# A change to a kernel

A Trainium2 kernel in raw Bass for eight cores. Each change is traced through the code before it is run; then its result is given, and at the end why.

## The inputs

From the reference program:

~~~python
D_MODEL = 1024
BATCH = 2
SEQ = 8192
DEPTH = 1
GLA_HEADS = 4
GLA_DK = 128
GLA_DV = 256
GLA_RANK = 16
GLA_TAU = 16.0
GLA_CHUNK = 64
GLA_QK = GLA_HEADS * GLA_DK
GLA_V = GLA_HEADS * GLA_DV
SGU_GROUPS = 8
SGU_CH = D_MODEL // SGU_GROUPS
SGU_W = SGU_GROUPS * SGU_CH
SGU_CHUNK = 128
PEER_HEADS = 8
PEER_NKEYS = 128
PEER_NEXP = PEER_NKEYS * PEER_NKEYS
PEER_DQ = 256
PEER_TOPK = 16
PEER_BLOCK = 128
EPS = 1e-6
IN_SIZES = (GLA_QK, GLA_QK, GLA_V, GLA_V, GLA_RANK, SGU_W, SGU_W, D_MODEL, D_MODEL)
IN_WIDTH = sum(IN_SIZES)
IN_SPLITS = [int(s) for s in np.cumsum(IN_SIZES)[:-1]]
def setup_inputs(seed: int = 0) -> dict:
    key = jax.random.key(seed)
    ks = jax.random.split(key, 24)
    f32 = jnp.float32
    L, D = DEPTH, D_MODEL
    def nrm(k, shape, scale):
        return jax.random.normal(k, shape, f32) * scale
    return {
        'x': nrm(ks[0], (BATCH, SEQ, D), 1.0),
        'c': nrm(ks[1], (BATCH, D), 1.0),
        'w_ada': nrm(ks[2], (L, D, 6 * D), 0.5 * D ** -0.5),
        'b_ada': nrm(ks[3], (L, 6 * D), 0.02),
        'norm1_w': 1.0 + nrm(ks[4], (L, D), 0.02),
        'w_in': nrm(ks[5], (L, D, IN_WIDTH), D ** -0.5),
        'w_alpha_up': nrm(ks[6], (L, GLA_RANK, GLA_QK), GLA_RANK ** -0.5),
        'b_alpha': nrm(ks[7], (L, GLA_QK), 0.1),
        'gla_norm_w': 1.0 + nrm(ks[8], (L, GLA_V), 0.02),
        'sgu_ln_w': 1.0 + nrm(ks[9], (L, SGU_W), 0.02),
        'sgu_ln_b': nrm(ks[10], (L, SGU_W), 0.02),
        'sgu_w': nrm(ks[11], (L, SGU_GROUPS, SGU_CHUNK, SGU_CHUNK), 0.5 * SGU_CHUNK ** -0.5),
        'sgu_b': 1.0 + nrm(ks[12], (L, SGU_GROUPS, SGU_CHUNK), 0.02),
        'w_out': nrm(ks[13], (L, D, D), D ** -0.5),
        'norm2_w': 1.0 + nrm(ks[14], (L, D), 0.02),
        'peer_w_q': nrm(ks[15], (L, D, PEER_HEADS * PEER_DQ), D ** -0.5),
        'peer_keys1': nrm(ks[16], (L, PEER_NKEYS, PEER_DQ // 2), (PEER_DQ // 2) ** -0.5),
        'peer_keys2': nrm(ks[17], (L, PEER_NKEYS, PEER_DQ // 2), (PEER_DQ // 2) ** -0.5),
        'peer_down': nrm(ks[18], (L, PEER_NEXP, D), D ** -0.5),
        'peer_up': nrm(ks[19], (L, PEER_NEXP, D), D ** -0.5),
        'final_norm_w': 1.0 + nrm(ks[20], (D,), 0.02),
    }
~~~

## The kernel

This version passes the check below. Parts that the changes do not touch are left out, as marked.

~~~python
import contextlib
import numpy as np
import concourse.bass as bass
import concourse.mybir as mybir
from concourse.bass_utils import run_bass_kernel_spmd
F32 = mybir.dt.float32
BF16 = mybir.dt.bfloat16
U32 = mybir.dt.uint32
AF = mybir.ActivationFunctionType
ALU = mybir.AluOpType
AX = mybir.AxisListType
EPS = 1e-6
NT = 16
D = 1024
IN_SIZES = (512, 512, 1024, 1024, 16, 1024, 1024, 1024, 1024)
IN_OFF = [int(v) for v in np.cumsum((0,) + IN_SIZES)]
OQ, OK_, OV, OR, OALR, OSU, OSV, OGA, OGB = IN_OFF[:9]
NPRE = 48
# ... lines 19 to 27 stand in the diff
class Mem:
    def __init__(self, nc, base=20608, limit=229376):
        self.nc = nc
# ... lines 31 to 33 left out
    def alloc(self, name, shape, dt):
        size = 1
        for s in shape[1:]:
            size *= s
        size *= {F32: 4, BF16: 2, U32: 4}[dt]
        size = (size + 63) // 64 * 64
        assert self.off + size <= self.limit, (name, self.off, size)
        self.n += 1
        t = self.nc.alloc_sbuf_tensor_at("%s_%d" % (name, self.n), list(shape), dt, offset=self.off)
        self.off += size
        return t
def build():
    nc = bass.Bass("TRN2", target_bir_lowering=False)
    M = Mem(nc)
    alloc = M.alloc
    def dram(name, shape, kind="ExternalInput", dt=F32):
        return nc.dram_tensor(name, list(shape), dt, kind=kind).ap()
# ... lines 51 to 66 left out
    k2T_d = dram("keys2T", [128, 128])
    downT_d = dram("downT", [128, 128, 8, 128])
    up_d = dram("up", [128, 128, D])
# ... lines 70 to 75 stand in the diff
    wq_v = wq_d.rearrange("(c p) e -> p c e", p=128)
    P01 = nc.alloc_psum_tensor("P01", [128, 1024], F32)
    P23 = nc.alloc_psum_tensor("P23", [128, 1024], F32)
    P45 = nc.alloc_psum_tensor("P45", [128, 1024], F32)
    P67 = nc.alloc_psum_tensor("P67", [128, 1024], F32)
    W0 = P01[:, :]; W1 = P23[:, :]; W2 = P67[:, :]
    W0a = P01[:, 0:512]; W0b = P01[:, 512:1024]
    W2a = P67[:, 0:512]; W2b = P67[:, 512:1024]
    PA = P45[:, 0:512]; PB = P45[:, 512:1024]
    PAb = PA.bitcast(BF16)
    W01 = [W0, W1]
    ident_f = alloc("ident_f", [128, 128], F32)
# ... lines 88 to 101 stand in the diff
    balpha_f = alloc("balpha_f", [1, 512], F32)
    lnwB = alloc("lnwB", [128, D], F32)
    lnbB = alloc("lnbB", [128, D], F32)
# ... lines 105 to 160 left out
    p1buf = [
        dict(xt=xt[:], xn=Fs[0][:], hT=hT[:], v=v_bf[:], alrT=alrT, bufE=bufE[:], lbuf=lbuf[:], ktail=ktail[:],
             dec=dec, ss=ss, rstd=rstd, Ww=P01[:, :], Wx=P23[:, :], Bc=P23[:, 0:512], Bd=P23[:, 512:1024]),
        dict(xt=Fs[1][:], xn=Fs[2][:], hT=vln[:].rearrange("p (c t) -> p c t", c=8), v=F3h[:, 0:512].bitcast(BF16),
             alrT=alrT1, bufE=F3h[:, 512:1024], lbuf=expnG[:], ktail=qd[:].rearrange("p h t -> p (h t)"),
# ... lines 166 to 172 stand in the diff
    idxT3 = [idx1T, idx2T, gT]
# ... lines 174 to 179 stand in the diff
    xt2b = [alloc("xt2_%d" % i, [128, D], F32) for i in range(2)]
    xn2b = [alloc("xn2_%d" % i, [128, D], F32) for i in range(2)]
    qTb = [alloc("qT_%d" % i, [128, 16, 128], BF16) for i in range(2)]
# ... lines 183 to 199 left out
    diag = alloc("diag", [128, 128], F32)
    ss2 = alloc("ss2", [128, 4], F32)
    rstd2 = alloc("rstd2", [128, 4], F32)
# ... lines 203 to 209 stand in the diff
    p1w = [alloc("p1w%d" % i, [128, SBT, 128], BF16) for i in range(2)]
# ... lines 211 to 219 stand in the diff
    with st:
        phase_done = sem("phase_done")
        def end_phase(e, n):
# ... lines 223 to 244 left out
        def sp_setup(e):
# ... lines 246 to 258 left out
            for hf in range(2):
                if hf:
                    e.wait_ge(woutg_done, 1)
                e.dma_start(out=wo_tmp[:], in_=wout_v[:, hf * 4:(hf + 1) * 4, :]).then_inc(d_wo, 16)
# ... lines 263 to 277 left out
        def pool_setup(e):
# ... lines 279 to 282 left out
            e.memset(neghalf[:], -0.5)
# ... lines 284 to 289 left out
        def dve_setup(e):
            e.wait_ge(cnst_pool, 3)
            e.tensor_copy(out=iota_b[:], in_=iota_f[:])
            e.tensor_single_scalar(out=ident_f[:], in_=tmpA[:], scalar=0.0, op=ALU.is_equal).then_inc(cnst_dve, 1)
# ... lines 294 to 297 left out
            e.tensor_scalar(out=tmpB[:], in0=iota_f[:], scalar1=64.0, scalar2=cj[:, 0:1],
                            op0=ALU.is_ge, op1=ALU.is_equal).then_inc(cnst_dve, 1)
            e.wait_ge(cnst_dve, 4)
            e.tensor_tensor(out=maskU[:], in0=maskS[:], in1=tmpB[:], op=ALU.mult).then_inc(cnst_dve, 1)
            e.wait_ge(cnst_dve, 5)
            e.tensor_scalar(out=Lm[:], in0=maskU[:], scalar1=-1.0 / 16.0, scalar2=None, op0=ALU.mult)
            e.tensor_tensor(out=Rm[:], in0=tmpB[:], in1=maskU[:], op=ALU.subtract).then_inc(cnst_dve, 1)
            e.wait_ge(cnst_dve, 6)
            e.tensor_scalar(out=Rm[:], in0=Rm[:], scalar1=-1.0 / 16.0, scalar2=None, op0=ALU.mult)
            e.wait_ge(sig_done, 1)
            e.tensor_tensor(out=sigc[:], in0=sigc[:], in1=cT[:], op=ALU.mult).then_inc(cnst_dve, 1)
# ... lines 309 to 311 left out
            e.tensor_tensor(out=WsT[:], in0=sgu_tmp[:], in1=maskS[:].unsqueeze(1).to_broadcast([128, 8, 128]), op=ALU.mult)
            for g in range(12):
                e.wait_ge(ada_mm, g + 1)
                e.wait_ge(d_bada[g % 2], 16 * (g // 2 + 1))
                e.tensor_tensor(out=modB[:, g * 512:(g + 1) * 512], in0=PA, in1=bb[g % 2][:], op=ALU.add).then_inc(modB_done, 1)
            for n, (dst, _) in enumerate(COLSRC):
                for ch in range(8):
                    e.wait_ge(colT_mm, 8 * n + ch + 1)
                    e.tensor_copy(out=cols[:, dst, ch:ch + 1], in_=PB[:, 0:1]).then_inc(cols_done, 1)
            e.wait_ge(cols_done, 40)
            e.wait_ge(d_small, 80)
            for di, ci in ((0, 0), (2, 1)):
                e.scalar_tensor_tensor(out=cols[:, di, :], in0=cols[:, di, :], scalar=1.0, in1=colv[:, ci, :], op0=ALU.add, op1=ALU.mult)
            e.wait_ge(modB_done, 12)
            for hf in range(2):
                e.wait_ge(d_wo, 16 * (hf + 1))
                e.tensor_tensor(out=woutg[:, hf * 4:(hf + 1) * 4, :], in0=wo_tmp[:],
                                in1=modB[:, 2 * D:3 * D].unsqueeze(1).to_broadcast([128, 4, D]), op=ALU.mult).then_inc(woutg_done, 1)
            end_phase(e, 1)
        def pe_setup(e):
# ... lines 332 to 341 left out
            for n, (_, off) in enumerate(COLSRC):
                for ch in range(8):
                    if 8 * n + ch:
                        e.wait_ge(cols_done, 8 * n + ch)
                    e.transpose(PB[:, 0:128], modB[:, off + ch * 128: off + (ch + 1) * 128], ident_f[:]).then_inc(colT_mm, 1)
# ... lines 347 to 372 left out
        d_cvt = sem("d_cvt")
# ... lines 374 to 389 left out
        def act_prefix(e):
            def s0(k, B):
# ... lines 392 to 395 left out
                e.activation(out=B["xn"], in_=B["xt"], func=AF.Square, accum_out=B["ss"][:, 0:1]).then_inc(p_sq, 1)
            def s1(k, B):
                e.wait_ge(p_rstd, k + 1)
                e.wait_ge(p_sq, k + 1)
                e.activation(out=B["xn"], in_=B["xt"], func=AF.Copy, scale=B["rstd"][:, 0:1]).then_inc(p_xn, 1)
# ... lines 401 to 408 left out
            def s3(k, B):
# ... lines 410 to 412 left out
                e.activation(out=B["alrT"][:], in_=B["Bd"][0:16, 0:128], func=AF.Copy).then_inc(p_alrT, 1)
# ... lines 414 to 434 left out
        def pool_prefix(e):
# ... lines 436 to 438 left out
            def s0(k, B):
# ... lines 440 to 442 left out
                e.tensor_scalar(out=B["ss"][:, 1:2], in0=B["ss"][:, 0:1], scalar1=1.0 / D, scalar2=EPS, op0=ALU.mult, op1=ALU.add).then_inc(p_var, 1)
# ... lines 444 to 446 left out
                e.tensor_tensor(out=B["rstd"][:, 0:1], in0=B["ss"][:, 1:2], in1=neghalf[:, 0:1], op=ALU.pow).then_inc(p_rstd, 1)
            def cvt(step):
                if step % 2 == 0 and step < 128:
                    g = step // 4
                    if step % 4 == 0:
                        e.dma_start(out=scr_down[:, g * 4:(g + 1) * 4, :, :], in_=downT_d[:, g * 4:(g + 1) * 4, :, :]).then_inc(d_cvt, 16)
                    else:
                        e.dma_start(out=scr_up[:, g * 4:(g + 1) * 4, :], in_=up_d[:, g * 4:(g + 1) * 4, :]).then_inc(d_cvt, 16)
            stages({0: s0}, cvt)
            end_phase(e, 2)
        def dve_prefix(e):
# ... lines 458 to 465 left out
            def s4(k, B):
# ... lines 467 to 469 left out
                e.tensor_scalar(out=B["v"], in0=B["Ww"], scalar1=flags[:, k // 16:k // 16 + 1], scalar2=None, op0=ALU.mult).then_inc(p_vsb, 1)
            def s6(k, B):
# ... lines 472 to 474 left out
                e.tensor_tensor(out=B["ktail"], in0=B["Bc"], in1=B["bufE"], op=ALU.mult).then_inc(p_kt, 1)
# ... lines 476 to 490 left out
        def pe_prefix(e):
# ... lines 492 to 518 left out
            def s5(k, B):
                e.wait_ge(p_e, k + 1)
                e.wait_ge(p_l, k + 1)
                e.matmul(B["Bd"], lhsT=Rm[:], rhs=B["lbuf"], start=True, stop=True).then_inc(p_R, 1)
# ... lines 523 to 588 left out
        def sp_mixer(e):
            for i in range(NT):
                if i:
                    e.wait_ge(m_x1, i)
                    e.dma_start(out=out_d[(i - 1) * 128:i * 128, :], in_=xt[:]).then_inc(m_out, 16)
                    e.wait_ge(m_out, 16 * i)
                e.dma_start(out=xt[:], in_=xown[i * 128:(i + 1) * 128, :]).then_inc(m_x, 16)
            e.wait_ge(m_x1, NT)
            e.dma_start(out=out_d[(NT - 1) * 128:NT * 128, :], in_=xt[:]).then_inc(m_out, 16)
            e.wait_ge(m_out, 16 * NT)
            end_phase(e, 3)
        def pe_proj(e, dst, wt, c0, n=512):
# ... lines 601 to 603 left out
        def pe_mixer(e):
            W0v = W0.rearrange("p (h v) -> p h v", h=4)
            W1v = W1.rearrange("p (h v) -> p h v", h=4)
            for i in range(NT):
# ... lines 608 to 615 left out
                pe_proj(e, PA, wk, 0).then_inc(p_k, 1)
                pe_proj(e, W2a, wsu, 0)
                pe_proj(e, W2b, wsu, 512).then_inc(m_su, 1)
# ... lines 619 to 628 left out
                pe_proj(e, W2b, wsv, 512).then_inc(m_sv, 1)
                e.wait_ge(p_l, NPRE + i + 1)
                e.matmul(W0b, lhsT=Rm[:], rhs=lbuf[:], start=True, stop=True).then_inc(p_R, 1)
# ... lines 632 to 647 left out
                pe_proj(e, W2b, wgb, 512).then_inc(m_gb, 1)
# ... lines 649 to 693 left out
        def act_mixer(e):
# ... lines 695 to 697 left out
            e.activation(out=Sb0[:], in_=S_f[:], func=AF.Copy).then_inc(m_Sb0, 1)
            for i in range(NT):
                e.wait_ge(m_x, 16 * (i + 1))
                e.activation(out=xn[:], in_=xt[:], func=AF.Square, accum_out=ss[:, 0:1]).then_inc(p_sq, 1)
# ... lines 702 to 707 left out
                e.activation(out=u_[:], in_=W2, func=AF.Gelu).then_inc(m_u, 1)
                e.wait_ge(p_alr, NPRE + i + 1)
                e.activation(out=alrT[:], in_=PB[0:16, 0:128], func=AF.Copy).then_inc(p_alrT, 1)
# ... lines 711 to 715 left out
                e.activation(out=gv_[:], in_=W2, func=AF.Gelu).then_inc(m_gv, 1)
# ... lines 717 to 721 left out
                e.activation(out=expnG[:], in_=PB, func=AF.Exp, scale=-1.0).then_inc(m_eG, 1)
                e.wait_ge(m_gb, i + 1)
                e.wait_ge(m_vln, i + 1)
                e.activation(out=gv_[:], in_=W2, func=AF.Sigmoid).then_inc(m_sgb, 1)
                e.wait_ge(m_S, 2 * i + 1)
                e.activation(out=Sb1[:], in_=S_f[:], func=AF.Copy).then_inc(m_Sb1, 1)
                e.wait_ge(m_o, i + 1)
                for h in range(4):
                    ins = e.activation(out=t1v[:, h, :], in_=W0v[:, h, :], func=AF.Square, accum_out=ss[:, 2 + h:3 + h])
                ins.then_inc(m_osq, 1)
                e.wait_ge(m_S, 2 * i + 2)
                e.activation(out=Sb0[:], in_=S_f[:], func=AF.Copy).then_inc(m_Sb0, 1)
# ... lines 734 to 739 left out
                e.activation(out=hT[:].rearrange("p c t -> p (c t)"), in_=PAb[:, 0:1024], func=AF.Copy).then_inc(m_mTs, 1)
            end_phase(e, 3)
        def dve_mixer(e):
# ... lines 743 to 748 left out
            for i in range(NT):
                e.wait_ge(p_sq, NPRE + i + 1)
                e.tensor_scalar(out=ss[:, 1:2], in0=ss[:, 0:1], scalar1=1.0 / D, scalar2=EPS, op0=ALU.mult, op1=ALU.add).then_inc(p_var, 1)
                e.wait_ge(p_rstd, NPRE + i + 1)
                e.tensor_scalar(out=xn[:], in0=xt[:], scalar1=rstd[:, 0:1], scalar2=None, op0=ALU.mult).then_inc(p_xn, 1)
                e.wait_ge(p_xT, NPRE + i + 1)
                for ch in range(4):
                    ins = e.tensor_scalar(out=hT[:, ch, :], in0=W0[:, ch * 128:(ch + 1) * 128],
                                          scalar1=cols[:, 0, ch:ch + 1], scalar2=cols[:, 1, ch:ch + 1], op0=ALU.mult, op1=ALU.add)
                ins.then_inc(p_hT_dve, 1)
                e.wait_ge(p_v, NPRE + i + 1)
                e.tensor_scalar(out=v_bf[:], in0=W1, scalar1=flags[:, 3:4], scalar2=None, op0=ALU.mult).then_inc(p_vsb, 1)
                e.wait_ge(p_eR, NPRE + i + 1)
                e.wait_ge(p_k, NPRE + i + 1)
                e.tensor_tensor(out=ktail[:], in0=PA, in1=bufE[:], op=ALU.mult).then_inc(p_kt, 1)
                e.wait_ge(m_gv, i + 1)
                for hf in range(2):
                    ins = e.bn_stats(out=bnst[:, hf, :], in_=gv_[:, hf * 512:(hf + 1) * 512])
# ... lines 767 to 770 left out
                e.tensor_scalar(out=ss[:, 6:7], in0=mv[:, 1:2], scalar1=EPS, scalar2=None, op0=ALU.add).then_inc(m_lvar, 1)
                e.wait_ge(m_qT, i + 1)
                e.wait_ge(m_eG, i + 1)
                e.scalar_tensor_tensor(out=qdf, in0=W0a, scalar=128.0 ** -0.5, in1=lbuf[:], op0=ALU.mult, op1=ALU.mult).then_inc(m_qd, 1)
                e.wait_ge(m_kT, i + 1)
                e.tensor_tensor(out=kif, in0=W0b, in1=expnG[:], op=ALU.mult).then_inc(m_ki, 1)
                e.wait_ge(m_lrstd, i + 1)
                e.tensor_scalar(out=gv_[:], in0=gv_[:], scalar1=mv[:, 0:1], scalar2=rstd[:, 6:7], op0=ALU.subtract, op1=ALU.mult).then_inc(m_gvn, 1)
                e.wait_ge(m_AT, i + 1)
                e.tensor_tensor(out=ATm[:], in0=PA.rearrange("p (h t) -> p h t", h=4),
                                in1=maskU[:].unsqueeze(1).to_broadcast([128, 4, 128]), op=ALU.mult).then_inc(m_ATm, 1)
                e.wait_ge(p_dec, NPRE + i + 1)
                e.wait_ge(m_Sb0, i + 1)
                for c in range(2):
# ... lines 785 to 788 left out
                    for h in range(4):
                        ins = e.scalar_tensor_tensor(out=S_f[:, h, :], in0=S_f[:, h, :], scalar=dec[:, h, c:c + 1], in1=W1v[:, h, :],
                                                     op0=ALU.mult, op1=ALU.add)
                    ins.then_inc(m_S, 1)
                e.wait_ge(m_osq, i + 1)
                e.tensor_scalar(out=ss[:, 2:6], in0=ss[:, 2:6], scalar1=1.0 / 256.0, scalar2=EPS, op0=ALU.mult, op1=ALU.add).then_inc(m_ovar, 1)
                e.wait_ge(m_sr, i + 1)
                e.tensor_tensor(out=t2_[:], in0=W1, in1=t2_[:], op=ALU.mult).then_inc(m_silu, 1)
                e.wait_ge(m_s, i + 1)
                for g in range(8):
                    ins = e.scalar_tensor_tensor(out=u_[:, g * 128:(g + 1) * 128], in0=W2[:, g * 128:(g + 1) * 128],
                                                 scalar=Bsgu[:, g:g + 1], in1=u_[:, g * 128:(g + 1) * 128], op0=ALU.add, op1=ALU.mult)
# ... lines 801 to 803 left out
                for h in range(4):
                    ins = e.scalar_tensor_tensor(out=t1v[:, h, :], in0=W0v[:, h, :], scalar=rstd[:, 2 + h:3 + h],
                                                 in1=t2v[:, h, :], op0=ALU.mult, op1=ALU.mult)
# ... lines 807 to 809 left out
                e.tensor_tensor(out=vln[:], in0=t1_[:], in1=u_[:], op=ALU.add).then_inc(m_mrg, 1)
                e.wait_ge(m_y, i + 1)
                e.tensor_tensor(out=xt[:], in0=W0, in1=xt[:], op=ALU.add).then_inc(m_x1, 1)
            end_phase(e, 3)
        def pool_mixer(e):
            e.memset(q0[:], 0.0)
            e.memset(q1[:], 0.0)
            for i in range(NT):
                e.wait_ge(p_var, NPRE + i + 1)
                e.tensor_tensor(out=rstd[:, 0:1], in0=ss[:, 1:2], in1=neghalf[:, 0:1], op=ALU.pow).then_inc(p_rstd, 1)
                e.wait_ge(m_lvar, i + 1)
                e.tensor_tensor(out=rstd[:, 6:7], in0=ss[:, 6:7], in1=neghalf[:, 0:1], op=ALU.pow).then_inc(m_lrstd, 1)
# ... lines 822 to 825 left out
                e.tensor_tensor(out=gv_[:], in0=gv_[:], in1=lnwB[:], op=ALU.mult).then_inc(m_lnw, 1)
                e.wait_ge(m_lnw, i + 1)
                e.tensor_tensor(out=vln[:], in0=gv_[:], in1=lnbB[:], op=ALU.add).then_inc(m_vln, 1)
                e.wait_ge(m_ovar, i + 1)
                e.tensor_tensor(out=rstd[:, 2:6], in0=ss[:, 2:6], in1=neghalf[:, 0:4], op=ALU.pow).then_inc(m_orstd, 1)
                e.wait_ge(m_silu, i + 1)
                e.tensor_tensor(out=t2_[:], in0=t2_[:], in1=gnwB[:], op=ALU.mult).then_inc(m_gn, 1)
                e.wait_ge(m_us, i + 1)
                e.wait_ge(m_sgb, i + 1)
                e.tensor_tensor(out=u_[:], in0=u_[:], in1=gv_[:], op=ALU.mult).then_inc(m_usg, 1)
                e.wait_ge(m_sga, i + 1)
                e.tensor_tensor(out=t1_[:], in0=t1_[:], in1=t2_[:], op=ALU.mult).then_inc(m_t1, 1)
# ... lines 838 to 840 left out
        r_diag = sem("r_diag")
        r_g2 = sem("r_g2")
        r_g2B = sem("r_g2B")
# ... lines 844 to 849 stand in the diff
        r_sc = sem("r_sc")
        r_dve = sem("r_dve")
        r_ts = sem("r_ts")
# ... lines 853 to 856 left out
        r_scfree = sem("r_scfree")
        def sp_route(e):
            for i in range(NT):
# ... lines 860 to 865 stand in the diff
                e.dma_start(out=wqb[:, ch, :], in_=wq_v[:, ch, :]).then_inc(r_wq, 16)
            e.dma_start(out=k1T[:], in_=k1T_d[:, :]).then_inc(r_wq, 16)
            e.dma_start(out=k2T[:], in_=k2T_d[:, :]).then_inc(r_wq, 16)
            for i in range(NT):
                p = i % 2
                e.wait_ge(p_sq, NPRE + NT + i + 1)
                e.tensor_scalar(out=ss2[:, 2 + p:3 + p], in0=ss2[:, p:p + 1], scalar1=1.0 / D, scalar2=EPS, op0=ALU.mult, op1=ALU.add).then_inc(p_var, 1)
                e.wait_ge(p_var, NPRE + NT + i + 1)
                if i >= 2:
                    e.wait_ge(p_xn, NPRE + NT + i - 1)
                e.tensor_tensor(out=rstd2[:, p:p + 1], in0=ss2[:, 2 + p:3 + p], in1=neghalf[:, 0:1], op=ALU.pow).then_inc(p_rstd, 1)
            end_phase(e, 4)
        def act_route(e):
            e.dma_start(out=finwB[:], in_=rowv_d[0:1, :].to_broadcast([128, D])).then_inc(r_fin, 16)
            for ch in range(8):
                e.wait_ge(r_g2, ch + 1)
                e.activation(out=gate2B[:, ch * 128:(ch + 1) * 128], in_=PA[:, 0:128], func=AF.Copy).then_inc(r_g2B, 1)
            def front(i):
                p = i % 2
                e.wait_ge(r_x[p], 16 * (i // 2 + 1))
                if i >= 2:
                    e.wait_ge(p_xT, NPRE + NT + i - 1)
                    e.wait_ge(p_var, NPRE + NT + i - 1)
                e.activation(out=xn2b[p][:], in_=xt2b[p][:], func=AF.Square, accum_out=ss2[:, p:p + 1]).then_inc(p_sq, 1)
                e.wait_ge(p_sq, NPRE + NT + i + 1)
# ... lines 891 to 898 stand in the diff
                scf = scb[p][:].rearrange("p b k -> p (b k)")
                if i >= 2:
                    e.wait_ge(r_s, 2 * (i - 1))
                for hf in range(2):
                    e.wait_ge(r_q, 2 * i + hf + 1)
                    e.activation(out=qTf[:, hf * 1024:(hf + 1) * 1024], in_=W01[hf], func=AF.Copy).then_inc(r_qs, 1)
                if i >= 2:
                    e.wait_ge(r_scfree, i - 1)
                for hf in range(2):
                    e.wait_ge(r_s, 2 * i + hf + 1)
                    e.activation(out=scf[:, hf * 1024:(hf + 1) * 1024], in_=W01[hf], func=AF.Copy).then_inc(r_sc, 1)
            def back(i):
# ... lines 911 to 913 left out
                for a in range(3):
                    ins = e.activation(out=idxT3[a][:, i * 128:(i + 1) * 128], in_=PA[:, a * 128:(a + 1) * 128], func=AF.Copy)
                ins.then_inc(r_idTs, 1)
            front(0)
            for i in range(NT):
                if i + 1 < NT:
# ... lines 920 to 923 left out
        def pe_route(e):
            for ch in range(8):
# ... lines 926 to 928 left out
                e.matmul(PA[:, 0:128], lhsT=ones_f[:], rhs=diag[:], start=True, stop=True).then_inc(r_g2, 1)
            e.wait_ge(r_g2B, 8)
            e.wait_ge(r_wq, 160)
            def front(i):
                p = i % 2
                e.wait_ge(p_xn, NPRE + NT + i + 1)
                if i:
                    e.wait_ge(r_h2, i)
                for ch in range(8):
                    ins = e.transpose(W2[:, ch * 128:(ch + 1) * 128], xn2b[p][:, ch * 128:(ch + 1) * 128], ident_f[:])
                ins.then_inc(p_xT, 1)
                e.wait_ge(r_h2, i + 1)
                if i:
                    e.wait_ge(r_sc, 2 * i)
# ... lines 943 to 949 stand in the diff
                for blk in range(16):
                    dst = W01[blk // 8][:, (blk % 8) * 128:(blk % 8 + 1) * 128]
                    if blk % 8 == 0:
                        e.wait_ge(r_qs, 2 * i + blk // 8 + 1)
                    ins = e.matmul(dst, lhsT=qTb[p][:, blk, :], rhs=(k1T if blk % 2 == 0 else k2T)[:], start=True, stop=True)
                    if blk % 8 == 7:
                        ins.then_inc(r_s, 1)
            def back(i):
# ... lines 958 to 960 left out
                for a in range(3):
                    ins = e.transpose(PA[:, a * 128:(a + 1) * 128], idx_tm[:, a, :], ident_f[:])
                ins.then_inc(r_idT, 1)
            front(0)
            for i in range(NT):
                if i + 1 < NT:
# ... lines 967 to 969 left out
        def dve_route(e):
            done = 0
            e.tensor_copy(out=iota16[:], in_=iota_f[:, 0:16]).then_inc(r_iota, 1)
            for ch in range(8):
                if ch:
                    e.wait_ge(r_g2, ch)
                e.tensor_scalar(out=diag[:], in0=ident_f[:], scalar1=cols[:, 4, ch:ch + 1], scalar2=None, op0=ALU.mult).then_inc(r_diag, 1)
            e.wait_ge(r_iota, 1)
            for i in range(NT):
# ... lines 979 to 999 left out
                for h in range(8):
                    cv = cand[:, h, :].rearrange("p (a b) -> p a b", a=16)
                    ins = e.tensor_tensor(out=cv, in0=vtop[:, 2 * h, :].unsqueeze(2).to_broadcast([128, 16, 16]),
                                          in1=vtop[:, 2 * h + 1, :].unsqueeze(1).to_broadcast([128, 16, 16]), op=ALU.add)
# ... lines 1004 to 1030 left out
                for w in range(2):
                    ohv = ohs[w][:].rearrange("p (h k) j -> p h k j", h=8)
                    for h in range(8):
                        ins = e.tensor_tensor(out=ohv[:, h, :, :], in0=kf[w][:, h, :].unsqueeze(2).to_broadcast([128, 16, 16]),
                                              in1=iota16[:].unsqueeze(1).to_broadcast([128, 16, 16]), op=ALU.is_equal)
                ins.then_inc(r_dve, 1); done += 1
                e.wait_ge(r_dve, done)
                for w in range(2):
                    ohv = ohs[w][:].rearrange("p (h k) j -> p h k j", h=8)
                    for h in range(8):
                        ins = e.tensor_tensor(out=ohv[:, h, :, :], in0=ohv[:, h, :, :],
                                              in1=itf[:, 2 * h + w, :].unsqueeze(1).to_broadcast([128, 16, 16]), op=ALU.mult)
                ins.then_inc(r_dve, 1); done += 1
                e.wait_ge(r_ee, i + 1)
                e.tensor_reduce(out=zz[:], in_=ee[:], axis=AX.X, op=ALU.add).then_inc(r_dve, 1); done += 1
# ... lines 1046 to 1049 left out
                for w in range(2):
                    e.tensor_reduce(out=idx_tm[:, w, :], in_=ohs[w][:], axis=AX.X, op=ALU.add).then_inc(r_idx, 1)
                e.wait_ge(r_dve, done)
# ... lines 1053 to 1062 stand in the diff
        x_gelu = sem("x_gelu")
        x_W = sem("x_W")
# ... lines 1065 to 1207 stand in the diff
        def _(e):
            sp_setup(e)
            sp_prefix(e)
# ... lines 1211 to 1293 left out
~~~

## The check

Each version is built for the chip and then run in the instruction-level simulator with its race detector on. The run must end, and the outputs must be finite and agree with the reference within bounds. A version can fail by a data race, a semaphore race, a deadlock, NaN or inf, wrong values, a read of memory that it has not written, or a refusal by the build. The simulator fills memory that was never written with NaN and refuses most reads of bytes that still belong to an earlier tile.

## Change 1, to the kernel above

~~~diff
--- before.py
+++ after.py
@@ -19,9 +19,9 @@
 SKW = 4
 NST = 9
 TT = 256
-NB = 4
+NB = 2
 NBUF = 3
-SBT = 8
+SBT = 4
 NBLK = 2048 // TT
 SK = 2
 NSL = 4
@@ -70,6 +70,7 @@
     out_d = dram("out", [2048, D], kind="ExternalOutput")
     scr_down = nc.dram_tensor("scr_down", [128, 128, 8, 128], BF16).ap()
     scr_up = nc.dram_tensor("scr_up", [128, 128, D], BF16).ap()
+    scr_h2 = nc.dram_tensor("scr_h2", [128, 8, 2048], BF16).ap()
     win_v = win_d.rearrange("(c p) e -> p c e", p=128)
     wada_v = wada_d.rearrange("(c p) e -> p c e", p=128)
     wout_v = wout_d.rearrange("(c p) e -> p c e", p=128)
@@ -88,14 +89,14 @@
     ident_b = alloc("ident_b", [128, 128], BF16)
     iota_f = alloc("iota_f", [128, 128], F32)
     iota_b = alloc("iota_b", [128, 128], BF16)
-    Lm = alloc("Lm", [128, 128], F32)
-    Rm = alloc("Rm", [128, 128], F32)
-    maskU = alloc("maskU", [128, 128], F32)
     ones_f = alloc("ones_f", [128, 128], F32)
     neghalf = alloc("neghalf", [128, 8], F32)
     flags = alloc("flagsb", [128, 4], F32)
     cols = alloc("cols", [128, 6, 8], F32)
     mark_p3 = M.off
+    Lm = alloc("Lm", [128, 128], F32)
+    Rm = alloc("Rm", [128, 128], F32)
+    maskU = alloc("maskU", [128, 128], F32)
     Bsgu = alloc("Bsgu", [128, 8], F32)
     WsT = alloc("WsT", [128, 8, 128], BF16)
     wup_f = alloc("wup_f", [16, 512], F32)
@@ -166,7 +167,6 @@
              dec=dec1, ss=ss1, rstd=rstd1, Ww=P45[:, :], Wx=P67[:, :], Bc=P67[:, 0:512], Bd=P67[:, 512:1024]),
     ]
     M.off = mark_p3
-    h2T = alloc("h2T", [128, 8, 2048], BF16)
     idx1T = alloc("idx1T", [128, 2048], BF16)
     idx2T = alloc("idx2T", [128, 2048], BF16)
     gT = alloc("gT", [128, 2048], BF16)
@@ -174,6 +174,7 @@
     gate2B = alloc("gate2B", [128, D], F32)
     finwB = alloc("finwB", [128, D], F32)
     mark_p3t = M.off
+    h2t = [alloc("h2t%d" % i, [128, 8, 128], BF16) for i in range(2)]
     wqb = alloc("wqb", [128, 8, 2048], BF16)
     k1T = alloc("k1T", [128, 128], BF16)
     k2T = alloc("k2T", [128, 128], BF16)
@@ -203,7 +204,8 @@
     work16 = alloc("work16", [128, 16, 128], F32)
     w8 = work16[:].rearrange("p (h a) k -> p h (a k)", h=8)
     M.off = mark_p3t
-    G = alloc("G", [128, 128, TT], BF16)
+    Gb = [alloc("G%d" % i, [128, 128, TT], BF16) for i in range(2)]
+    h2b = [alloc("h2b%d" % i, [128, 8, TT], BF16) for i in range(2)]
     dbuf = [alloc("dbuf%d" % i, [128, NB, 8, 128], BF16) for i in range(NBUF)]
     ubuf = [alloc("ubuf%d" % i, [128, NB, D], BF16) for i in range(NBUF)]
     p2oh = [alloc("p2oh%d" % i, [128, SBT, 128], BF16) for i in range(2)]
@@ -211,9 +213,11 @@
     Ab = [alloc("Ab%d" % i, [128, TT], BF16) for i in range(NSL)]
     Wb = [alloc("Wb%d" % i, [128, TT], BF16) for i in range(NSL)]
     x3 = [alloc("x3_%d" % i, [128, D], F32) for i in range(2)]
-    y3 = [alloc("y3_%d" % i, [128, D], F32) for i in range(2)]
+    y3 = alloc("y3", [128, D], F32)
     ss3 = alloc("ss3", [128, 4], F32)
     rstd3 = alloc("rstd3", [128, 4], F32)
+    Gps = [W2a, W2b]
+    Aps = [PA[:, 0:TT], PB[:, 0:TT]]
     st = contextlib.ExitStack()
     def sem(name):
         return st.enter_context(nc.semaphore(name))
@@ -844,6 +848,7 @@
         r_iota = sem("r_iota")
         r_x = [sem("r_x%d" % i) for i in range(2)]
         r_h2 = sem("r_h2")
+        r_h2st = [sem("r_h2st%d" % i) for i in range(2)]
         r_q = sem("r_q")
         r_qs = sem("r_qs")
         r_s = sem("r_s")
@@ -860,6 +865,13 @@
                 if i >= 2:
                     e.wait_ge(p_xn, NPRE + NT + i - 1)
                 e.dma_start(out=xt2b[i % 2][:], in_=out_d[i * 128:(i + 1) * 128, :]).then_inc(r_x[i % 2], 16)
+                if i:
+                    e.wait_ge(r_h2, i)
+                    e.dma_start(out=scr_h2[:, :, (i - 1) * 128:i * 128], in_=h2t[(i - 1) % 2][:]).then_inc(r_h2st[(i - 1) % 2], 16)
+            e.wait_ge(r_h2, NT)
+            e.dma_start(out=scr_h2[:, :, (NT - 1) * 128:NT * 128], in_=h2t[(NT - 1) % 2][:]).then_inc(r_h2st[(NT - 1) % 2], 16)
+            for p in range(2):
+                e.wait_ge(r_h2st[p], 16 * (NT // 2))
             end_phase(e, 4)
         def pool_route(e):
             for ch in range(8):
@@ -891,8 +903,11 @@
                 e.wait_ge(p_rstd, NPRE + NT + i + 1)
                 e.activation(out=xn2b[p][:], in_=xt2b[p][:], func=AF.Copy, scale=rstd2[:, p:p + 1]).then_inc(p_xn, 1)
                 e.wait_ge(p_xT, NPRE + NT + i + 1)
+                if i >= 2:
+                    e.wait_ge(r_h2st[p], 16 * (i // 2))
+                    e.wait_ge(r_q, 2 * (i - 1))
                 for ch in range(8):
-                    ins = e.activation(out=h2T[:, ch, i * 128:(i + 1) * 128], in_=W2[:, ch * 128:(ch + 1) * 128], func=AF.Identity,
+                    ins = e.activation(out=h2t[p][:, ch, :], in_=W2[:, ch * 128:(ch + 1) * 128], func=AF.Identity,
                                        scale=cols[:, 2, ch:ch + 1], bias=cols[:, 3, ch:ch + 1])
                 ins.then_inc(r_h2, 1)
                 qTf = qTb[p][:].rearrange("p b t -> p (b t)")
@@ -943,7 +958,7 @@
                 for blk in range(16):
                     dst = W01[blk // 8][:, (blk % 8) * 128:(blk % 8 + 1) * 128]
                     for ch in range(8):
-                        ins = e.matmul(dst, lhsT=wqb[:, ch, blk * 128:(blk + 1) * 128], rhs=h2T[:, ch, i * 128:(i + 1) * 128],
+                        ins = e.matmul(dst, lhsT=wqb[:, ch, blk * 128:(blk + 1) * 128], rhs=h2t[p][:, ch, :],
                                        start=(ch == 0), stop=(ch == 7))
                     if blk % 8 == 7:
                         ins.then_inc(r_q, 1)
@@ -1053,10 +1068,10 @@
                 e.tensor_tensor(out=idx_tm[:, 2, :].rearrange("p (h k) -> p h k", h=8), in0=ee[:],
                                 in1=zz[:].unsqueeze(2).to_broadcast([128, 8, 16]), op=ALU.mult).then_inc(r_idx, 1)
             end_phase(e, 4)
-        x_p2 = sem("x_p2")
-        x_p1 = sem("x_p1")
+        x_oh = sem("x_oh")
         x_g = sem("x_g")
         x_G = sem("x_G")
+        x_h = [sem("x_h%d" % i) for i in range(2)]
         x_d = [sem("x_d%d" % i) for i in range(NBUF)]
         x_u = [sem("x_u%d" % i) for i in range(NBUF)]
         x_dn = sem("x_dn")
@@ -1065,143 +1080,179 @@
         x_up = sem("x_up")
         x_x = [sem("x_x%d" % i) for i in range(2)]
         x_y = sem("x_y")
-        x_xy = sem("x_xy")
+        x_add = sem("x_add")
         x_sq = sem("x_sq")
         x_var = sem("x_var")
         x_rstd = sem("x_rstd")
         x_o = sem("x_o")
         x_fin = [sem("x_fin%d" % i) for i in range(2)]
         NQ = 128 // NB
-        NG = TT // 4
+        NG = TT // SBT
+        NSTEP = 128 * NBLK
         def sp_experts(e):
-            e.wait_ge(d_cvt, 64 * 16)
-            for T in range(NBLK):
-                for q in range(NQ):
-                    n = T * NQ + q
-                    b = n % NBUF
-                    if n >= NBUF:
-                        e.wait_ge(x_dn, 128 * T + NB * (q - NBUF + 1))
-                    e.dma_start(out=dbuf[b][:], in_=scr_down[:, q * NB:(q + 1) * NB, :, :]).then_inc(x_d[b], 16)
-                    if n >= NBUF:
-                        e.wait_ge(x_up, 128 * T + NB * (q - NBUF + 1))
-                    e.dma_start(out=ubuf[b][:], in_=scr_up[:, q * NB:(q + 1) * NB, :]).then_inc(x_u[b], 16)
+            def load_h2(T):
+                if T >= 2:
+                    e.wait_ge(x_dn, 128 * (T - 1))
+                e.dma_start(out=h2b[T % 2][:], in_=scr_h2[:, :, T * TT:(T + 1) * TT]).then_inc(x_h[T % 2], 16)
+            def load_x(T):
                 for tt in range(2):
-                    r0 = T * TT + tt * 128
                     if T:
                         e.wait_ge(x_fin[tt], 16 * T)
+                    r0 = T * TT + tt * 128
                     e.dma_start(out=x3[tt][:], in_=out_d[r0:r0 + 128, :]).then_inc(x_x[tt], 16)
+            def store(T):
                 for tt in range(2):
                     r0 = T * TT + tt * 128
                     e.wait_ge(x_o, 2 * T + tt + 1)
-                    e.dma_start(out=out_d[r0:r0 + 128, :], in_=y3[tt][:]).then_inc(x_fin[tt], 16)
+                    e.dma_start(out=out_d[r0:r0 + 128, :], in_=x3[tt][:]).then_inc(x_fin[tt], 16)
+            e.wait_ge(d_cvt, 64 * 16)
+            load_h2(0)
+            for n in range(NBLK * NQ):
+                T, q = n // NQ, n % NQ
+                b = n % NBUF
+                if n >= NBUF:
+                    e.wait_ge(x_dn, NB * (n - NBUF + 1))
+                e.dma_start(out=dbuf[b][:], in_=scr_down[:, q * NB:(q + 1) * NB, :, :]).then_inc(x_d[b], 16)
+                if n >= NBUF:
+                    e.wait_ge(x_up, NB * (n - NBUF + 1))
+                e.dma_start(out=ubuf[b][:], in_=scr_up[:, q * NB:(q + 1) * NB, :]).then_inc(x_u[b], 16)
+                if q == 16 and T:
+                    store(T - 1)
+                if q == 24:
+                    load_x(T)
+                if q == 40 and T + 1 < NBLK:
+                    load_h2(T + 1)
+            store(NBLK - 1)
             for tt in range(2):
                 e.wait_ge(x_fin[tt], 16 * NBLK)
             end_phase(e, 5)
         def dve_experts(e):
-            for T in range(NBLK):
-                for s in range(TT // SBT):
-                    n = T * (TT // SBT) + s
-                    q = n % 2
-                    if n >= 2:
-                        e.wait_ge(x_g, 2 * (n - 1))
-                    for tl in range(SBT):
-                        tk = T * TT + s * SBT + tl
-                        ins = e.tensor_scalar(out=p2oh[q][:, tl, :], in0=iota_b[:], scalar1=idx2T[:, tk:tk + 1], scalar2=None, op0=ALU.is_equal)
-                        if tl == SBT - 1:
-                            ins.then_inc(x_p2, 1)
-                        ins = e.tensor_scalar(out=p1w[q][:, tl, :], in0=iota_b[:], scalar1=idx1T[:, tk:tk + 1], scalar2=gT[:, tk:tk + 1],
-                                              op0=ALU.is_equal, op1=ALU.mult)
-                        if tl == SBT - 1:
-                            ins.then_inc(x_p1, 1)
+            def onehots(n):
+                b = n % 2
+                if n >= 2:
+                    e.wait_ge(x_g, n - 1)
+                for tl in range(SBT):
+                    tk = n * SBT + tl
+                    e.tensor_scalar(out=p2oh[b][:, tl, :], in0=iota_b[:], scalar1=idx2T[:, tk:tk + 1], scalar2=None, op0=ALU.is_equal)
+                    ins = e.tensor_scalar(out=p1w[b][:, tl, :], in0=iota_b[:], scalar1=idx1T[:, tk:tk + 1], scalar2=gT[:, tk:tk + 1],
+                                          op0=ALU.is_equal, op1=ALU.mult)
+                ins.then_inc(x_oh, 1)
+            def add(T):
                 e.wait_ge(x_up, 128 * (T + 1))
                 for tt in range(2):
-                    if T:
-                        e.wait_ge(x_fin[tt], 16 * T)
-                    e.tensor_tensor(out=y3[tt][:], in0=W01[tt], in1=gate2B[:], op=ALU.mult).then_inc(x_y, 1)
+                    if 2 * T + tt:
+                        e.wait_ge(x_sq, 2 * T + tt)
+                        e.wait_ge(x_add, 2 * T + tt)
+                    e.tensor_tensor(out=y3[:], in0=W01[tt], in1=gate2B[:], op=ALU.mult).then_inc(x_y, 1)
+                    e.wait_ge(x_x[tt], 16 * (T + 1))
+                    e.wait_ge(x_y, 2 * T + tt + 1)
+                    e.tensor_tensor(out=x3[tt][:], in0=x3[tt][:], in1=y3[:], op=ALU.add).then_inc(x_add, 1)
+            def var(T):
+                e.wait_ge(x_sq, 2 * (T + 1))
+                if T:
+                    e.wait_ge(x_rstd, T)
+                e.tensor_scalar(out=ss3[:, 2:4], in0=ss3[:, 0:2], scalar1=1.0 / D, scalar2=EPS, op0=ALU.mult, op1=ALU.add).then_inc(x_var, 1)
+            def final(T):
+                e.wait_ge(x_rstd, T + 1)
                 for tt in range(2):
-                    e.wait_ge(x_sq, 2 * T + tt + 1)
-                    e.tensor_scalar(out=ss3[:, 2 + tt:3 + tt], in0=ss3[:, tt:tt + 1], scalar1=1.0 / D, scalar2=EPS, op0=ALU.mult, op1=ALU.add).then_inc(x_var, 1)
-                    e.wait_ge(x_rstd, 2 * T + tt + 1)
-                    e.scalar_tensor_tensor(out=y3[tt][:], in0=x3[tt][:], scalar=rstd3[:, tt:tt + 1], in1=finwB[:], op0=ALU.mult, op1=ALU.mult).then_inc(x_o, 1)
+                    e.scalar_tensor_tensor(out=x3[tt][:], in0=x3[tt][:], scalar=rstd3[:, tt:tt + 1], in1=finwB[:], op0=ALU.mult, op1=ALU.mult).then_inc(x_o, 1)
+            for n in range(NG * NBLK):
+                onehots(n)
+                T, g = n // NG - 2, n % NG
+                if T >= 0 and g == 1:
+                    add(T)
+                if T >= 0 and g == 4:
+                    var(T)
+                if T >= 0 and g == 6:
+                    final(T)
+            for T in range(NBLK - 2, NBLK):
+                add(T)
+                var(T)
+                final(T)
             end_phase(e, 5)
         def act_experts(e):
-            for T in range(NBLK):
-                if T:
-                    e.wait_ge(x_W, 128 * T)
-                for g in range(NG):
-                    n = T * NG + g
-                    e.wait_ge(x_g, n + 1)
-                    e.activation(out=G[:, :, g * 4:g * 4 + 4], in_=(W2a, W2b)[n % 2].rearrange("p (t i) -> p i t", t=4), func=AF.Copy).then_inc(x_G, 1)
-                for i2 in range(128):
-                    n = T * 128 + i2
-                    e.wait_ge(x_dn, n + 1)
-                    if n >= NSL:
-                        e.wait_ge(x_W, n - NSL + 1)
-                    e.activation(out=Ab[n % NSL][:], in_=(PA, PB)[n % 2][:, 0:TT], func=AF.Gelu).then_inc(x_gelu, 1)
+            def evict(n):
+                T, g = n // NG, n % NG
+                if g == 0 and T >= 2:
+                    e.wait_ge(x_W, 128 * (T - 1))
+                e.wait_ge(x_g, n + 1)
+                e.activation(out=Gb[T % 2][:, :, g * SBT:(g + 1) * SBT], in_=Gps[n % 2].rearrange("p (t i) -> p i t", t=SBT), func=AF.Copy).then_inc(x_G, 1)
+            def square(T):
                 for tt in range(2):
-                    e.wait_ge(x_xy, 2 * T + tt + 1)
-                    e.activation(out=y3[tt][:], in_=x3[tt][:], func=AF.Square, accum_out=ss3[:, tt:tt + 1]).then_inc(x_sq, 1)
+                    e.wait_ge(x_add, 2 * T + tt + 1)
+                    e.activation(out=y3[:], in_=x3[tt][:], func=AF.Square, accum_out=ss3[:, tt:tt + 1]).then_inc(x_sq, 1)
+            for g in range(NG):
+                evict(g)
+            for n in range(NSTEP):
+                T, step = n // 128, n % 128
+                e.wait_ge(x_dn, n + 1)
+                if n >= NSL:
+                    e.wait_ge(x_W, n - NSL + 1)
+                e.activation(out=Ab[n % NSL][:], in_=Aps[n % 2], func=AF.Gelu).then_inc(x_gelu, 1)
+                if step % 2 == 1 and T + 1 < NBLK:
+                    evict((T + 1) * NG + step // 2)
+                if step == 5 and T:
+                    square(T - 1)
+            square(NBLK - 1)
             end_phase(e, 5)
         def pool_experts(e):
-            for T in range(NBLK):
-                e.wait_ge(x_G, NG * (T + 1))
-                for i2 in range(128):
-                    n = T * 128 + i2
-                    e.wait_ge(x_gelu, n + 1)
-                    if n >= NSL:
-                        e.wait_ge(x_up, n - NSL + 1)
-                    e.tensor_tensor(out=Wb[n % NSL][:], in0=Ab[n % NSL][:], in1=G[:, i2, :], op=ALU.mult).then_inc(x_W, 1)
-                for tt in range(2):
-                    e.wait_ge(x_x[tt], 16 * (T + 1))
-                    e.wait_ge(x_y, 2 * T + tt + 1)
-                    e.tensor_tensor(out=x3[tt][:], in0=x3[tt][:], in1=y3[tt][:], op=ALU.add).then_inc(x_xy, 1)
-                for tt in range(2):
-                    e.wait_ge(x_var, 2 * T + tt + 1)
-                    e.tensor_tensor(out=rstd3[:, tt:tt + 1], in0=ss3[:, 2 + tt:3 + tt], in1=neghalf[:, 0:1], op=ALU.pow).then_inc(x_rstd, 1)
+            def rstd_of(T):
+                e.wait_ge(x_var, T + 1)
+                if T:
+                    e.wait_ge(x_o, 2 * T)
+                e.tensor_tensor(out=rstd3[:, 0:2], in0=ss3[:, 2:4], in1=neghalf[:, 0:2], op=ALU.pow).then_inc(x_rstd, 1)
+            for n in range(NSTEP):
+                T, i2 = n // 128, n % 128
+                if i2 == 0:
+                    e.wait_ge(x_G, NG * (T + 1))
+                e.wait_ge(x_gelu, n + 1)
+                if n >= NSL:
+                    e.wait_ge(x_up, n - NSL + 1)
+                e.tensor_tensor(out=Wb[n % NSL][:], in0=Ab[n % NSL][:], in1=Gb[T % 2][:, i2, :], op=ALU.mult).then_inc(x_W, 1)
+                if i2 == 16 and T:
+                    rstd_of(T - 1)
+            rstd_of(NBLK - 1)
             end_phase(e, 5)
         def pe_experts(e):
-            for T in range(NBLK):
-                t0 = T * TT
-                for g in range(NG):
-                    n = T * NG + g
-                    s = n // 2
-                    q = s % 2
-                    if n % 2 == 0:
-                        e.wait_ge(x_p2, s + 1)
-                        e.wait_ge(x_p1, s + 1)
+            def build_g(n):
+                b = n % 2
+                e.wait_ge(x_oh, n + 1)
+                if n >= 2:
+                    e.wait_ge(x_G, n - 1)
+                for tl in range(SBT):
+                    ins = e.matmul(Gps[b][:, tl * 128:(tl + 1) * 128], lhsT=p1w[b][:, tl, :], rhs=p2oh[b][:, tl, :], start=True, stop=True)
+                ins.then_inc(x_g, 1)
+            for g in range(NG):
+                build_g(g)
+            for n in range(NSTEP + SK):
+                if n < NSTEP:
+                    T, step = n // 128, n % 128
+                    blk, j = n // NB, n % NB
+                    if j == 0:
+                        e.wait_ge(x_d[blk % NBUF], 16 * (blk // NBUF + 1))
+                    if step == 0:
+                        e.wait_ge(x_h[T % 2], 16 * (T // 2 + 1))
                     if n >= 2:
-                        e.wait_ge(x_G, n - 1)
-                    for tl in range(4):
-                        tloc = (n % 2) * 4 + tl
-                        ins = e.matmul((W2a, W2b)[n % 2][:, tl * 128:(tl + 1) * 128], lhsT=p1w[q][:, tloc, :], rhs=p2oh[q][:, tloc, :], start=True, stop=True)
-                    ins.then_inc(x_g, 1)
-                for step in range(128 + SK):
-                    if step < 128:
-                        n = T * 128 + step
-                        blk = n // NB
-                        j = n % NB
-                        if j == 0:
-                            e.wait_ge(x_d[blk % NBUF], 16 * (blk // NBUF + 1))
-                        if n >= 2:
-                            e.wait_ge(x_gelu, n - 1)
-                        for ch in range(8):
-                            ins = e.matmul((PA, PB)[n % 2][:, 0:TT], lhsT=dbuf[blk % NBUF][:, j, ch, :], rhs=h2T[:, ch, t0:t0 + TT], start=(ch == 0), stop=(ch == 7))
-                        ins.then_inc(x_dn, 1)
-                    if step >= SK:
-                        i2 = step - SK
-                        n = T * 128 + i2
-                        blk = n // NB
-                        j = n % NB
-                        if j == 0:
-                            e.wait_ge(x_u[blk % NBUF], 16 * (blk // NBUF + 1))
-                        e.wait_ge(x_W, n + 1)
+                        e.wait_ge(x_gelu, n - 1)
+                    for ch in range(8):
+                        ins = e.matmul(Aps[n % 2], lhsT=dbuf[blk % NBUF][:, j, ch, :], rhs=h2b[T % 2][:, ch, :], start=(ch == 0), stop=(ch == 7))
+                    ins.then_inc(x_dn, 1)
+                    if step % 2 == 1 and T + 1 < NBLK:
+                        build_g((T + 1) * NG + step // 2)
+                if n >= SK:
+                    m = n - SK
+                    T, i2 = m // 128, m % 128
+                    blk, j = m // NB, m % NB
+                    if j == 0:
+                        e.wait_ge(x_u[blk % NBUF], 16 * (blk // NBUF + 1))
+                    e.wait_ge(x_W, m + 1)
+                    for tt in range(2):
                         if i2 == 0 and T:
-                            e.wait_ge(x_y, 2 * T)
-                        for tt in range(2):
-                            for hf in range(2):
-                                ins = e.matmul(W01[tt][:, hf * 512:(hf + 1) * 512], lhsT=Wb[n % NSL][:, tt * 128:(tt + 1) * 128],
-                                               rhs=ubuf[blk % NBUF][:, j, hf * 512:(hf + 1) * 512], start=(i2 == 0), stop=(i2 == 127))
-                        ins.then_inc(x_up, 1)
+                            e.wait_ge(x_y, 2 * (T - 1) + tt + 1)
+                        for hf in range(2):
+                            ins = e.matmul(W01[tt][:, hf * 512:(hf + 1) * 512], lhsT=Wb[m % NSL][:, tt * 128:(tt + 1) * 128],
+                                           rhs=ubuf[blk % NBUF][:, j, hf * 512:(hf + 1) * 512], start=(i2 == 0), stop=(i2 == 127))
+                    ins.then_inc(x_up, 1)
             end_phase(e, 5)
         block = st.enter_context(nc.Block())
         @block.sync
~~~

### Trace

1. Hunks in order.
 - NB 4→2 and SBT 8→4.
 - New DRAM tensor `scr_h2`.
 - `Lm`, `Rm`, `maskU` move behind `mark_p3`.
 - `h2T` goes. `h2t` (two 128-token tiles) is added to the route region.
 - `Gb` is doubled, `h2b` is added, and `y3` becomes one tile. `Gps` (banks 6, 7) and `Aps` (banks 4, 5) are named.
 - `r_h2st` is added. `sp_route` stores `h2t`, `act_route` writes it, and `pe_route` reads it.
 - `x_p2`/`x_p1` become `x_oh`, `x_xy` becomes `x_add`, and `x_h` is new.
 - All five experts functions are rewritten so that blocks overlap.

2. Space, experts phase. Constants before `mark_p3`: 512+256+512+256+512+64+64+192 = 2368, so `mark_p3` is 20608+2368 = 22976, taking `base` as the starting offset.
 `idx1T`, `idx2T`, `gT` take 12288, and `gate2B`, `finwB` take 8192, so `mark_p3t` = 43456.
 Then: `Gb` 131072, `h2b` 8192, `dbuf` 12288, `ubuf` 12288, `p2oh` 2048, `p1w` 2048, `Ab` 2048, `Wb` 2048, `x3` 8192, `y3` 4096, `ss3` and `rstd3` 128. The sum is 184448.
 The end is 227904 against the limit 229376, so it fits with 1472 bytes to spare.

3. `Lm`, `Rm`, `maskU` now share bytes with `idx1T` and its neighbours. Is any of them used after the mixer? The printed route and experts code uses `ident_f`, `ones_f`, `neghalf`, `cols`, `iota_f`, `iota_b`, all still before `mark_p3`. The printed uses of the three moved tiles lie in setup, prefix and mixer, ahead of `end_phase(e, 3)`.

4. `h2t` reuse. At tile i=2, p=0, ACT waits `r_h2st[0]` ≥ 16*(2//2) = 16, which is the store of tile 0, and `r_q` ≥ 2, which is both query halves of tile 0. At i=15, p=1: `r_h2st[1]` ≥ 112, seven odd stores (tiles 1 to 13), and `r_q` ≥ 28, tile 13.
 Could SP fail to issue the store of tile 0 before ACT needs it? SP issues it at i=1 after `r_h2` ≥ 1, with no dependence on tile 2.
 One store per parity is in flight at a time, as the DMA page's rule on shared semaphores asks: the store of tile i follows `r_h2` ≥ i+1, whose producer waited for the store of tile i-2. At the end SP waits 128 on each parity. The later read of `scr_h2` is therefore of landed data.

5. Operands. `h2t[p][:, ch, :]` is a bf16 SBUF rhs of [128,128]. The DMA is bf16 to bf16 from SP, so no cast is asked of the hardware descriptor path. Pool's `pow` reads only SBUF (`ss3`, `neghalf`), as GpSimd may not touch PSUM.

6. One-hots and G. `onehots(n)` waits `x_g` ≥ n-1, so group n-2 has been consumed. `build_g(n)` waits `x_oh` ≥ n+1 and, from n=2, `x_G` ≥ n-1, so the bank of n-2 has been read. Does one `x_oh` on the last `p1w` write cover the `p2oh` writes before it? The Trainium skill calls the Vector queue strict FIFO, and `x_oh` sits on the last instruction of the group.
 Each G matmul is its own start/stop group in disjoint columns, so clearing a bank's bits does no harm.

7. Weights. Block n≥3 waits `x_dn` ≥ 2*(n-2), the end of block n-3, the former holder of slot n%3. `ubuf` does the same with `x_up`. PE waits `x_d[blk%3]` ≥ 16*(blk//3+1). The counts agree. `load_x(0)` at q=24 and `load_h2(1)` at q=40 wait for nothing in block 0.

8. Block 0 on all engines. PE builds groups 0 to 63, then at odd steps groups 64 to 127. At n=127 it builds group 127; ACT evicts it after gelu 127, making `x_G` 128, which Pool wants at n=128. `Ab` (`x_W` ≥ n-3) and `Wb` (`x_up` ≥ n-3) rotate over four slots with the up matmul two steps behind. No block-0 wait lacks an increment.

9. The block boundary, PE side. n=128: dn(128), then up of m=126. n=129: dn(129), `build_g(128)`, then up of m=127, making `x_up` 128. n=130: dn(130), `x_dn` 131, no build at an even step. Then m=128 has i2=0 and T=1, so for tt=0 it waits `x_y` ≥ 1 and for tt=1 it waits `x_y` ≥ 2.
 dn(131) is queued behind that second wait.

10. The boundary, DVE side. After `onehots(129)`, T = 129//64-2 = 0 and g=1, so `add(0)` runs. `x_up` ≥ 128 has been met. For tt=0 the condition `2 * T + tt` is 0, so `y3` is written from `W01[0]`, `x_y` becomes 1, `x_x[0]` ≥ 16 holds, and `x_add` becomes 1.
 For tt=1: `e.wait_ge(x_sq, 2 * T + tt)` needs `x_sq` ≥ 1 before the multiplication that would make `x_y` 2.

11. Who raises `x_sq`? Only `square`, in ACT. Its first call is `if step == 5 and T: square(T - 1)`, at n=133, after the gelu of n=133. That gelu waits `x_dn` ≥ 134. The gelus of 131 and 132 come earlier in the same in-order stream and want 132 and 133.
 PE has delivered 131 and stands in n=130. ACT therefore stops at gelu 131, short of `square(0)`.

12. Is there a way out? The chain is: PE, at tt=1 of m=128, wants `x_y` 2. DVE wants `x_sq` 1. ACT wants `x_dn` 132 for gelu 131. PE gives that only at n=131. `x_y` is raised nowhere but in `add`, and `x_dn` nowhere but in this PE loop. Each wait sits in its engine's program ahead of the instruction the next engine needs, and no timing changes that.
 The single `y3`, shared by the product and the square's output, ties the second half of `add` to ACT, while PE's boundary wait sits before step 5.

13. Remaining places, briefly. `var(0)` at g=4 and `final(0)` at g=6 lie behind the blocked `add(0)`. SP's `store(0)` at q=16 of block 1 needs `x_o`, also behind it. The tail calls for T=6 and 7 are not reached.

14. Forecast: the route phase and block 0 close on their waits, and space fits. No earlier race or bad read was found in the printed lines. At the first block boundary a three-engine cycle (PE on `x_y` 2, DVE on `x_sq` 1, ACT on `x_dn` 132) closes on every schedule, so the run should stop there in deadlock.

Verdict before the run: it deadlocks (chance of passing: 3 in 100).

### Result

The version deadlocked.

~~~text
DeadlockException: Deadlock detected!
simulate(): machine quiescent with 5 timeline(s) still parked — deadlock:
  Core 0: ACT waits for PE, PE waits for DVE, DVE waits for ACT.
  Core 0: ACT is stuck at I-5809 (EventSemaphore, just before kernel.py:1191): x_dn (Sem226) is 131 and must be >= 132. PE I-36586 (Matmult, kernel.py:1238) would add 1, but comes 11 instructions after I-36575, where PE is stuck; 892 more instructions would add to it.
  Core 0: PE is stuck at I-36575 (EventSemaphore, just before kernel.py:1253): x_y (Sem232) is 1 and must be >= 2. DVE I-15931 (TensorTensor, kernel.py:1146) would add 1, but comes 2 instructions after I-15929, where DVE is stuck; 14 more instructions would add to it.
  Core 0: DVE is stuck at I-15929 (EventSemaphore, just before kernel.py:1146): x_sq (Sem234) is 0 and must be >= 1. ACT I-5823 (Activation, kernel.py:1183) would add 1, but comes 14 instructions after I-5809, where ACT is stuck; 15 more instructions would add to it.
  Core 0: PL is stuck at I-20750 (EventSemaphore, just before kernel.py:1211): x_gelu (Sem227) is 131 and must be >= 132. ACT I-5811 (Activation, kernel.py:1191) would add 1, but comes 2 instructions after I-5809, where ACT is stuck; 892 more instructions would add to it.
  Core 0: SP is stuck at I-716 (EventSemaphore, just before kernel.py:1118): x_up (Sem229) is 128 and must be >= 130. PE I-36577 (Matmult, kernel.py:1253) would add 1, but comes 2 instructions after I-36575, where PE is stuck; 895 more instructions would add to it.
~~~

## Trying a fix

Steps 10 to 12 found it: x_y 1 of 2, x_sq 0 of 1, x_dn 131 of 132. Both products must precede the squares. `final(0)` at `g == 6` similarly withholds group 135's one-hots, while `x_rstd` needs step 16, behind step 15's `build_g(135)`; it must come later.

~~~diff
--- before.py
+++ after.py
@@ -1141,6 +1141,7 @@
                 e.wait_ge(x_up, 128 * (T + 1))
                 for tt in range(2):
+                    if T:
+                        e.wait_ge(x_sq, 2 * T)
                     if 2 * T + tt:
-                        e.wait_ge(x_sq, 2 * T + tt)
                         e.wait_ge(x_add, 2 * T + tt)
                     e.tensor_tensor(out=y3[:], in0=W01[tt], in1=gate2B[:], op=ALU.mult).then_inc(x_y, 1)
@@ -1164,5 +1165,5 @@
                 if T >= 0 and g == 4:
                     var(T)
-                if T >= 0 and g == 6:
+                if T >= 0 and g == 12:
                     final(T)
             for T in range(NBLK - 2, NBLK):
@@ -1180,5 +1181,7 @@
             def square(T):
                 for tt in range(2):
-                    e.wait_ge(x_add, 2 * T + tt + 1)
+                    e.wait_ge(x_add, 2 * T + 2)
+                    if tt:
+                        e.wait_ge(x_sq, 2 * T + 1)
                     e.activation(out=y3[:], in_=x3[tt][:], func=AF.Square, accum_out=ss3[:, tt:tt + 1]).then_inc(x_sq, 1)
             for g in range(NG):
~~~

DVE reaches `x_y` 2 without ACT; the squares then reuse `y3` after both additions, with a self-wait between their writes. With `final` at group 12, PE can pass step 16 and Pool can raise `x_rstd`; PE first needs the next one-hots at step 27. SP has issued weights through step 33 before its `store` wait. Space is unchanged. The remaining risk is an earlier-hidden race or a wrong value in later blocks. Chance of passing: 88 in 100.

The patched version passed the check.

The run confirms the three hunks together, not on a chip; neither the `g == 12` line nor the `x_sq` self-wait was tested alone. The patch cures both cycles. It keeps the single `y3`: the first square now follows the second addition, where change 1 put it before the second product. Twice "must" is too strong: a separate tile for the square's output would free the second product, and `rstd_of` at an earlier `i2` would also do.

## Why change 1 failed

The rule, from the code and message: a cycle closes when each wait precedes, in its engine's program, the increment the next engine needs. Before the change each half had its own `y3` tile and PE's boundary wait on `x_y` needed no square of the block just ended, so DVE could issue both products while ACT was still behind. The one-hots of a block also ended before its down and up matmuls, and the final stage of a block waited for no step of a later block.

The second cycle was found by recount, not shown by a run. Its rule: a tail stage placed between one-hot groups may wait only for work that PE can reach with the groups already issued. At `g == 12` those reach past the step that feeds `rstd_of`.

On a chip the same in-order waits would never be met, so it would hang too; the debugging page lists unsatisfiable semaphore waits as a hang cause.

The trace in hindsight. The forecast was right, and steps 9 to 12 decided it. The space total of step 2 recounts correctly. One detail of step 3 is false: `Lm`, `Rm` and `maskU` take 1536 bytes from `mark_p3`, all inside the 4096 of `idx1T`, so they share no bytes with its neighbours; nothing turns on it. Step 13 stopped at "lie behind the blocked `add(0)`" and so missed the later cycle at `final(0)`; the patched version does not have it. Steps 3 and 13 cover only printed lines. The result shows the run reached the block boundary, so no error stopped it earlier in the route phase or block 0.

To carry over. When blocks are overlapped in one in-order loop per engine, follow each reused scratch tile's wait to the step where its increment is issued, and check that no engine must pass its own boundary wait to get there. Repeat it for each tail stage, not only the first cycle found.
